# A change to a kernel

A Trainium2 kernel in Tile. Each change is traced through the code before it is run; then its result is given, and at the end why.

## The inputs

From the reference program:

~~~python
D_MODEL = 1024
BATCH = 1
SEQ = 256
DEPTH = 1
N_MEM = 256
EPS = 1e-6
NEG = -1e30
A_HEADS = 16
A_HEAD_DIM = 64
A_WIDTH = A_HEADS * A_HEAD_DIM
MOBA_BLOCK = 256
MOBA_TOPK = 3
MOBA_Q_CHUNK = 32
ROPE_THETA = 10000.0
B_HEADS = 8
B_KEY_DIM = 128
B_VAL_DIM = D_MODEL // B_HEADS
B_KEY_WIDTH = B_HEADS * B_KEY_DIM
B_VAL_WIDTH = B_HEADS * B_VAL_DIM
HGRN_CHUNK = 64
X_HEADS = 4
X_HEAD_DIM = D_MODEL // X_HEADS
FFN_HIDDEN = ((8 * D_MODEL + 3 * 256 - 1) // (3 * 256)) * 256
IN_WIDTHS = (A_WIDTH, A_WIDTH, A_WIDTH, B_KEY_WIDTH, B_KEY_WIDTH, B_VAL_WIDTH, B_VAL_WIDTH, D_MODEL, D_MODEL)
IN_WIDTH = A_WIDTH * 3 + B_KEY_WIDTH * 2 + B_VAL_WIDTH * 2 + D_MODEL * 2
DEPTH_2 = 2
N_MIXERS = 4
HEAD_DIM = 64
Q_BLOCK = 128
D_FF = 2816
NEG_2 = -1e30
FORCE = 1e9
NSA_HQ = 16
NSA_HKV = 4
CMP_BLOCK = 32
CMP_STRIDE = 16
CMP_HIDDEN = 256
SEL_BLOCK = 64
SEL_TOPK = 16
NSA_WINDOW = 512
NSA_IN = NSA_HQ * HEAD_DIM + 6 * NSA_HKV * HEAD_DIM + 3 * NSA_HQ
DIFF_H = 8
GDN_H = 8
def setup_inputs(seed=0):
    out = dict(first_inputs(seed))
    for name, value in second_inputs(seed + 1).items():
        if name != "x":
            out[name + "_2"] = value
    return out
def setup_inputs(seed=0):
    import zlib
    import numpy as np
    out = dict(_drawn_inputs(seed))
    spreads = {}
    factors = {'norm_mix_g': 3.833,
     'hgrn_norm_g': 5.602,
     'norm_x_g': 8.0,
     'norm_mem_g': 8.0,
     'norm_ffn_g': 2.885,
     'ffn1_norm_2': 4.095,
     'mix_norm_2': 2.791,
     'ffn2_norm_2': 5.061,
     'nsa_q_norm_2': 8.0,
     'nsa_k_norm_2': 8.0,
     'nsa_cmp_pos_2': 7.91,
     'diff_q_norm_2': 5.183,
     'diff_k_norm_2': 6.27,
     'diff_subln_2': 6.478}
    for name, (base, spread) in spreads.items():
        noise = np.random.default_rng([zlib.crc32(name.encode()), seed]).standard_normal(out[name].shape)
        drawn = base * np.exp(spread * noise) if base else spread * noise
        out[name] = __import__('jax').numpy.asarray(drawn.astype(out[name].dtype))
    for name, factor in factors.items():
        out[name] = (out[name] * factor).astype(out[name].dtype)
    return out
~~~

## The kernel

This version passes the check below. Parts that the changes do not touch are left out, as marked.

~~~python
# ... lines 1 to 5 stand in the diff
from concourse import mybir
from concourse._compat import with_exitstack
F32 = mybir.dt.float32
F32R = mybir.dt.float32r
I32 = mybir.dt.int32
I8 = mybir.dt.int8
AF = mybir.ActivationFunctionType
ALU = mybir.AluOpType
AX = mybir.AxisListType
P = 128
S = 256
# ... lines 17 to 21 left out
def shape_constants():
# ... lines 23 to 25 left out
    for h in HG_LEVELS:
# ... lines 27 to 29 left out
        segs.append(same & np.where(second, (j >= mid) & (j <= t), (j > t) & (j < mid)))
        sels.append(same & (j % (2 * h) < h) & (t % (2 * h) >= h))
    segs.append(j > t)
    segs.append(j <= t)
    sels.append(j == t)
# ... lines 35 to 38 left out
    for tt, st in ((0, 0), (1, 0), (1, 1)):
        d = (tt * P + rows) - (st * P + np.arange(P)[None, :])
        blocks.append(np.where(d >= 0, d.astype(np.float64), 1e30))
    ndist = -np.concatenate(blocks, 1).astype(np.float32)
# ... lines 43 to 46 left out
    for tt in range(2):
# ... lines 48 to 57 left out
    return {"c_ident": ident, "c_small": np.ascontiguousarray(small), "c_dist": np.ascontiguousarray(ndist),
            "c_cmp": np.ascontiguousarray(cmpb), "c_seg": np.ascontiguousarray(hg), "c_sel": np.ascontiguousarray(sel)}
def split_terms(value, bits, n):
    out = []
    for k in range(n):
# ... lines 63 to 65 left out
        q = 2.0 ** (e - bits + 1)
        c = math.floor(value / q) * q if k < n - 1 else value
        out.append(c)
        value -= c
    return out
# ... lines 71 to 78 stand in the diff
    cpool = pool("consts")
    rawp = pool("raw")
    splitp = pool("split")
    bigp = pool("big")
    work = pool("work")
# ... lines 84 to 92 left out
    class Feat:
# ... lines 94 to 101 left out
        def pair(self, c):
            return self.tile(c // 4)[:, c % 4:c % 4 + 2, :].rearrange("p c t -> p (c t)")
    class Tok:
# ... lines 105 to 115 left out
    def wk(shape, s, bufs, dt=F32):
        tag, bufs = ("w2k", NW2K) if s in W2K else (s, bufs)
        return work.tile(shape, dt, name=nm(s), tag=tag, bufs=bufs)
    def tn(shape, s, bufs=4, dt=F32):
        return tiny.tile(shape, dt, name=nm(s), tag=s, bufs=bufs)
    def bank(s="at"):
        tag = "S" if s in BS else "T"
        return psat.tile([P, 512], F32, name=nm(s), tag=tag, bufs=2)
    BS = {"sc", "sx", "cs", "ch", "dc"}
# ... lines 125 to 142 left out
    GC = {"norm_mix_g": 192}
# ... lines 144 to 148 left out
    def load_gains():
        row = 0
        G.memset(gr, 0.0)
        G.memset(gr2, 0.0)
# ... lines 153 to 168 left out
    def transpose_gains():
        tp = bank("gt")
        late(T.transpose(tp[:, 0:128], gr, ident))
        late(T.transpose(tp[:, 128:192], gr2[:64], ident[:64, :64]))
        late(V.tensor_copy(gcol[:, 0:192], tp[:, 0:192]))
    def rsqrt(ms, n):
        yi = tn([P, 16], "rs_y", 6, I32)[:, :n]
        t = tn([P, 16], "rs_t", 4)[:, :n]
        V.tensor_scalar(yi, ms.bitcast(I32), 1, None, op0=ALU.logical_shift_right)
        V.tensor_scalar(yi, yi, -1.0, float(0x5F3759DF), op0=ALU.mult, op1=ALU.add)
        y = yi.bitcast(F32)
        for _ in range(3):
# ... lines 181 to 186 left out
    def sumsq_half(src, tt, n, ss, pin=lambda ins: ins):
        j = wk([P, 512], "sq", 2)
        pin(SC.activation(j, src(tt, n * 512, 512), AF.Square, accum_out=ss[:, 2 * tt + n:2 * tt + n + 1]))
    def finish_rstd(ss, k=None):
        ms = tn([P, 2], "ms", 4)
# ... lines 192 to 194 left out
        k = tn([P, 2], "rstd", 8) if k is None else k
        V.tensor_copy(k, r)
        return k
    pending = []
    hold = [0]
    def defer(fn, age=1):
        pending.append([age, fn])
    def tick():
# ... lines 203 to 209 stand in the diff
    def now(fn, age=0):
        fn(lambda ins: ins)
    def transposed_pair(src, c0, hi, lo, g, when=now, age=2):
        def f(pin):
            tp = bank("xt")
            for cc in range(2):
                for tt in range(2):
                    pin(T.transpose(tp[:, cc * 256 + tt * P:cc * 256 + (tt + 1) * P],
                                    src(tt, (c0 + cc) * P, P), ident))
            if g is None:
                split_evac(tp, hi.pair(c0), lo.pair(c0))
            else:
                for cc in range(2):
                    c = c0 + cc
                    src_ps = tp[:, cc * 256:(cc + 1) * 256]
                    SC.activation(hi(c), src_ps, AF.Copy, scale=g(c))
                    V.scalar_tensor_tensor(lo(c), src_ps, g(c), f32(hi(c)), op0=ALU.mult, op1=ALU.subtract)
        when(f, age)
# ... lines 228 to 230 left out
    def split_evac(ps, hi, lo):
        SC.activation(hi, ps, AF.Copy)
        V.tensor_tensor(lo, ps, f32(hi), ALU.subtract)
    def new_xT(s):
        return Feat(s + "h", F32R), Feat(s + "l", F32R)
    def load_norm_T(src, g, s):
        hi, lo = new_xT(s)
        ss = tn([P, 4], "ss", 4)
# ... lines 239 to 243 left out
    def rows_of(w):
        return lambda k0, nk: w[k0 * P:(k0 + nk) * P, :].rearrange("(c p) n -> p c n", p=P)
    def load_weights(w, k0, nk, cols, step=4, between=None):
        raw = rawp.tile([P, 4, 512], F32, name=nm("raw"), tag="raw", bufs=NRAW)
        for k in range(0, nk, step):
            m = min(step, nk - k)
# ... lines 250 to 256 left out
    def proj(xT, w, nchunks, evac, lead=False, rows=None, pre=None, final=False):
        hi, lo = xT
        kc = w.shape[0] // P
        rows = rows or rows_of(w)
        units = [(k, min(4, kc - k)) for k in range(0, kc, 4)]
        def products(o, c, tt, h, l):
# ... lines 263 to 269 stand in the diff
            T.matmul(o, b, h, start=False, stop=(c == kc - 1))
        groups = [[n] for n in range(len(nchunks))]
        if lead and len(nchunks) > 1:
            groups = [[0, 1]] + groups[2:]
        for grp in groups:
            ps = {}
            for n in grp:
                for tt in range(2):
                    ps[n, tt] = psmm.tile([P, 512], F32, name=nm("mm"), tag="mm", bufs=4)
            for k0, nk in units:
                for n in grp:
                    early = (pre or {}).pop((k0, n), None)
# ... lines 282 to 288 stand in the diff
                        V.tensor_tensor(wl[:, :m, :wd], raw[:, c0:c0 + m, :wd], f32(wh[:, :m, :wd]), ALU.subtract)
                        parts += [(k0 + c0 + cc, wh[:, cc, :wd], wl[:, cc, :wd]) for cc in range(m)]
                        if not by_tile:
                            for c, h, l in parts:
                                for tt in range(2):
# ... lines 294 to 305 stand in the diff
                pass
    def weave(main, fill, rate=None, at=()):
        acc = 0.0
# ... lines 309 to 316 stand in the diff
    def residual(xT, w, alpha, g, s, lead=True, rows=None):
        res = {}
        ss = tn([P, 4], "ss", 4)
        def evac(n, tt, ps):
            xs = x[:, tt, n * 512:(n + 1) * 512]
            V.scalar_tensor_tensor(xs, ps, alpha, xs, op0=ALU.mult, op1=ALU.add)
            if g is None:
                nc.sync.dma_start(out[0, tt * P:(tt + 1) * P, n * 512:(n + 1) * 512], xs)
                return
            if tt == 1:
                if "x" not in res:
                    res["x"] = new_xT(s)
                transposed_half(xa, n, res["x"][0], res["x"][1], g, defer)
                if n == 1:
                    res["r"] = tn([P, 2], "rstd", 8)
# ... lines 332 to 336 left out
                defer(f)
        return proj(xT, w, cols(0, D), evac, lead, rows, final=g is None), res
    def finish(gr):
        run(gr[0])
        return (*gr[1]["x"], gr[1]["r"]) if "x" in gr[1] else None
    def ffn(xT, rs, w_in, w_out, alpha, g, s):
# ... lines 343 to 346 left out
        def evac(n, tt, ps):
# ... lines 348 to 352 left out
            if tt == 1:
                def f(pin):
                    tp = bank("ht")
                    for cc in range(2):
                        for t2 in range(2):
                            pin(T.transpose(tp[:, cc * 256 + t2 * P:cc * 256 + (t2 + 1) * P],
                                            hs[n, t2][:, cc * P:(cc + 1) * P], ident))
                    split_evac(tp, hh.pair(2 * n), hl.pair(2 * n))
                defer(f)
        run(proj((xT[0], xT[1]), w_in,
                 [[(n * 256, 256), (nF + n * 256, 256)] for n in range(nF // 256)], evac, lead=True))
        return finish(residual((hh, hl), w_out, alpha, g, s, lead=False))
    def to_T(src, blocks, dst, scale=None, age=2):
        def part(b):
            def f(pin):
                tp = bank("tT")
                for i in range(2):
                    for tt in range(2):
                        pin(T.transpose(tp[:, i * 256 + tt * P:i * 256 + (tt + 1) * P], src(b + i, tt), ident))
                SC.activation(dst(b), tp, AF.Copy, scale=1.0 if scale is None else scale)
            return f
        for b in range(0, blocks, 2):
            defer(part(b), age)
    def segment_norm(ps2, rs, nseg, extra=None):
        w = nseg * 64
        ss = tn([P, 2, nseg], "sseg", 3)
        for tt in range(2):
# ... lines 380 to 383 left out
        V.tensor_scalar(sf, sf, 1.0 / 64, EPS, op0=ALU.mult, op1=ALU.add)
        r = rsqrt(sf, 2 * nseg).rearrange("p (t s) -> p t s", t=2)
        for tt in range(2):
            if extra is None:
                V.tensor_scalar(r[:, tt, :], r[:, tt, :], rs[:, tt:tt + 1], None, op0=ALU.mult)
# ... lines 389 to 407 stand in the diff
        flip[0] ^= 1
        if flip[0]:
            SC.activation(dst, src, AF.Copy)
        else:
            V.tensor_copy(dst, src)
    def act_copy(dst, src):
        SC.activation(dst, src, AF.Copy)
    def transpose_p(p, evac=evac_copy):
# ... lines 416 to 422 stand in the diff
    pre = {(0, 0): load_weights(rows_of(w_in), 0, 4, cols(2048, 2560)[0], 1, lambda: nc.sync.dma_start(
        x[:, :, 256:512], xsrc[:, :, 256:512]))}
    nc.sync.dma_start(x[:, :, 512:1024], xsrc[:, :, 512:1024])
    xT1 = xT1h, xT1l = new_xT("x1")
    g1 = lambda c: gc("norm_mix_g", c)
    tp = bank("gt")
    T.transpose(tp[:, 0:8], gr0, ident[:8, :8])
    V.tensor_copy(gcol[:, 192:200], tp[:, 0:8])
    transposed_half(xa, 0, xT1h, xT1l, g1)
# ... lines 432 to 440 stand in the diff
            sumsq_half(xa, tt, n, ss1, late)
    rs1 = finish_rstd(ss1)
    posf = cpool.tile([P, 2], F32, name="posf")
    late(V.tensor_copy(posf, pos_i))
    ang = wk([P, 2, 32], "ang", 1)
    for tt in range(2):
        late(V.tensor_scalar(ang[:, tt, :], freq, posf[:, tt:tt + 1], None, op0=ALU.mult))
# ... lines 448 to 451 left out
        V.tensor_scalar(kk, kk, MAGIC, MAGIC, op0=ALU.add, op1=ALU.subtract)
# ... lines 453 to 458 left out
    SC.activation(cs, ang, AF.Sin, scale=0.5)
# ... lines 460 to 462 left out
    for tt in range(2):
# ... lines 464 to 466 left out
    qTa, kTa, va = Feat("qTa"), Feat("kTa"), Tok("va")
    roped = {}
    def evac_qkv(n, tt, ps):
        if n < 2:
            SC.activation(va(tt, n * 512, 512), ps, AF.Copy, scale=rs1[:, tt:tt + 1])
# ... lines 472 to 481 left out
        G.tensor_tensor(qr, ta.rearrange("p h f -> p (h f)"), tb.rearrange("p h two f -> p (h two f)"), ALU.add)
        roped[n, tt] = qr
        if tt == 1:
            dst = (qTa, kTa)[kind]
            c0 = 4 * half
            to_T(lambda i, t2: roped[n, t2][:, i * P:(i + 1) * P], 4,
                 lambda b: dst.pair(c0 + b), age=3)
    evac_1.append(evac_qkv)
    ndist = cpool.tile([P, 384], F32, name="ndist")
    nc.gpsimd.dma_start(ndist, A["c_dist"])
    load_gains()
    lbl = [big([P, D], F32, "lbl") for _ in range(2)]
# ... lines 494 to 497 left out
    st0 = big([P, 1024], F32, "segf")
    nc.gpsimd.dma_start(st0, A["c_seg"][:, 0:1024])
    st1 = wk([P, P], "ax", 2)
    nc.gpsimd.dma_start(st1, A["c_seg"][:, 1024:1152])
    sel = cpool.tile([P, 1024], I8, name="sel")
# ... lines 503 to 509 stand in the diff
    late(V.tensor_tensor(lbl[0], lbl[0], lbl[1], ALU.subtract))
    SC.activation(lbl[0], lbl[0], AF.Tanh, scale=0.5)
    V.tensor_scalar(lc, lbl[0], -0.25, 0.25, op0=ALU.mult, op1=ALU.add)
    late(SC.activation(seg, st0, AF.Copy))
# ... lines 514 to 520 stand in the diff
        V.tensor_tensor(gx[:, i:i + 1], gc("nsa_q"), gc("nsa_k", i), ALU.mult)
    V.tensor_tensor(gx[:, 3:4], gc("diff_q"), gc("diff_k"), ALU.mult)
    V.tensor_scalar(gx[:, 4:5], gc("diff_subln_2"), 1.0 - LAM_INIT, None, op0=ALU.mult)
    V.tensor_tensor(gx[:, 8:16], gcol[:, GC["final_norm_g"]:GC["final_norm_g"] + 8],
                    gcol[:, GC["ffn1_norm_2"]:GC["ffn1_norm_2"] + 8], ALU.mult)
# ... lines 526 to 548 stand in the diff
    for a in amats:
        G.memset(a, 0.0)
    ssb = tn([P, 2, 8], "ssb", 1)
    yTh, yTl = new_xT("yb")
    ga = Tok("ga")
    def silu_tanh(ps, tt, dst):
        th = wk([P, 512], "th", 2)
        SC.activation(th, ps, AF.Tanh, scale=rsh[:, tt:tt + 1])
        z = wk([P, 512], "zz", 2)
        SC.activation(z, ps, AF.Copy, scale=rs1[:, tt:tt + 1])
        V.scalar_tensor_tensor(dst, th, 1.0, z, op0=ALU.add, op1=ALU.mult)
# ... lines 560 to 565 left out
        V.scalar_tensor_tensor(g, g, 1.0, ps, op0=ALU.add, op1=ALU.mult)
    class Hgrn:
# ... lines 568 to 570 left out
        def project(self):
            for c, f in ((4096, self.evac_f), (3072, self.evac_q), (5120, self.evac_i), (6144, self.evac_og)):
                if c == 4096:
                    self.fg = big([P, 2, 512], F32, "fg")
                    self.kT = big([P, 4, S], F32, "kTb")
                elif c == 3072:
                    self.qT = big([P, 4, S], F32, "qTb")
# ... lines 578 to 581 left out
                yield from proj(xT1, w_in, [[(c + self.n * 512, 512)]], f)
        def heads(self):
# ... lines 584 to 590 left out
            for hh_ in range(4):
                yield from self.head(hh_)
            self.finish()
        def evac_f(self, _, tt, ps):
            cs_ = slice(self.n * 512, (self.n + 1) * 512)
# ... lines 596 to 601 left out
            if tt == 1:
                to_T(lambda i, t2: self.tok["f", t2][:, i * P:(i + 1) * P], 4,
                     lambda b: self.kT[:, b:b + 2, :].rearrange("p c t -> p (c t)"), scale=-1.0)
        def evac_q(self, _, tt, ps):
# ... lines 606 to 608 left out
            if tt == 1:
                to_T(lambda i, t2: self.tok["q", t2][:, i * P:(i + 1) * P], 4,
                     lambda b: self.qT[:, b:b + 2, :].rearrange("p c t -> p (c t)"),
                     scale=0.5 * 128 ** -0.5)
        def evac_i(self, _, tt, ps):
            SC.activation(self.v[:, tt, :], ps, AF.Copy, scale=rs1[:, tt:tt + 1])
        def evac_og(self, _, tt, ps):
            silu_tanh(ps, tt, self.og[:, tt, :])
        def head(self, hh_):
            hd = 4 * self.n + hh_
            cs_ = slice(hh_ * P, (hh_ + 1) * P)
            qT, kT = self.qT[:, hh_, :], self.kT[:, hh_, :]
            e = [big([P, 4, 2, P], F32, "E") for _ in range(2)]
            r = [big([P, 4, 2, P], F32, "R") for _ in range(2)]
            for b in range(2):
                for tt in range(2):
                    ps = bank("dc")
                    parts = [(0, 512, 0)] if b == 0 else [(0, 384, 512), (384, 512, 896 + 128 * tt)]
                    for (a0, a1, m0) in parts:
                        m = seg1 if m0 == 1024 else seg[:, m0:m0 + a1 - a0]
                        T.matmul(ps[:, a0:a1], self.lfh[:, tt, cs_], m, start=True, stop=False)
                        T.matmul(ps[:, a0:a1], self.lfl[:, tt, cs_], m, start=False, stop=True)
                    SC.activation(e[b][:, :, tt, :], ps.rearrange("p (l t) -> p l t", l=4), AF.Exp)
            for l, h in enumerate(HG_LEVELS):
                ev = e[l // 4][:, l % 4].rearrange("p t (b two h) -> p (t b) two h", two=2, h=h)
                rv = r[l // 4][:, l % 4].rearrange("p t (b two h) -> p (t b) two h", two=2, h=h)
                qv = qT.rearrange("p (b two h) -> p b two h", two=2, h=h)
                kv = kT.rearrange("p (b two h) -> p b two h", two=2, h=h)
                V.tensor_tensor(rv[:, :, 1, :], ev[:, :, 1, :], qv[:, :, 1, :], ALU.mult)
                V.tensor_tensor(rv[:, :, 0, :], ev[:, :, 0, :], kv[:, :, 0, :], ALU.mult)
            V.tensor_tensor(r[1][:, 3, 0, :], e[1][:, 3, 0, :], kT[:, 0:P], ALU.mult)
            V.tensor_tensor(r[1][:, 3, 1, :], e[1][:, 3, 1, :], qT[:, P:2 * P], ALU.mult)
            yield
            am = amats[hd % 2]
            for l2 in range(4):
                ps = bank("am")
                for i in range(2):
                    l = 2 * l2 + i
                    for tt in range(2):
                        o = ps[:, i * 256 + tt * P:i * 256 + (tt + 1) * P]
                        if l < 7:
                            rr = r[l // 4][:, l % 4, tt, :]
                            T.matmul(o, rr, rr, start=True, stop=True)
                        else:
                            T.matmul(o, kT[:, tt * P:(tt + 1) * P], qT[:, tt * P:(tt + 1) * P], start=True, stop=True)
# ... lines 654 to 657 left out
            ps = bank("ax")
            T.matmul(ps[:, 0:P], r[1][:, 3, 0, :], r[1][:, 3, 1, :], start=True, stop=True)
            ax = wk([P, P], "ax", 2)
            SC.activation(ax, ps[:, 0:P], AF.Copy)
            o = bank("ob")
            T.matmul(o[:, 0:P], am[:, 0, :], self.v[:, 0, cs_], start=True, stop=True)
            T.matmul(o[:, P:2 * P], ax, self.v[:, 0, cs_], start=True, stop=False)
            T.matmul(o[:, P:2 * P], am[:, 1, :], self.v[:, 1, cs_], start=False, stop=True)
# ... lines 666 to 670 left out
            yield
        def finish(self):
            n = self.n
            ms = tn([P, 2, 4], "msd", 2)
# ... lines 675 to 678 left out
                yv = self.og[:, tt, :].rearrange("p (h v) -> p h v", v=P)
                V.tensor_tensor(yv, yv, rb[:, tt * 4:tt * 4 + 4, None].to_broadcast([P, 4, P]), ALU.mult)
            transposed_half(lambda tt, a, w: self.og[:, tt, a % 512:a % 512 + w], n, yTh, yTl,
                            lambda c: gc("hgrn_norm_g", c))
    hg0 = Hgrn(0)
# ... lines 684 to 690 stand in the diff
        yield from proj(xT1, w_in, cols(7168, 8192), evac_gate(ga))
        yield from proj((oTah, oTal), A["w_br_attn"][0], cols(0, D), evac_ya)
        yield from hg1.project()
    weave(hg0.heads(), fill0(), 1.25)
# ... lines 695 to 701 left out
    def evac_kv(n, tt, ps):
# ... lines 703 to 706 left out
        SC.activation(kt, ps, AF.Copy, scale=rsm[:, tt:tt + 1])
        tokk["m", n, tt] = kt
        if tt == 1:
            to_T(lambda i, t2: tokk["m", n, t2][:, i * P:(i + 1) * P], 4,
                 lambda b: kTm.pair(4 * n + b))
    gb = Tok("gb")
    kv = proj((mTh, mTl), A["wkv_x"][0], cols(0, 2048), evac_kv)
# ... lines 714 to 720 stand in the diff
    def evac_yb(n, tt, ps):
        g = gb(tt, n * 512, 512)
        V.scalar_tensor_tensor(g, g, 1.0, ps, op0=ALU.add, op1=ALU.mult)
        V.tensor_tensor(g, g, ga(tt, n * 512, 512), ALU.add)
        if tt == 1:
# ... lines 726 to 733 stand in the diff
        V.tensor_scalar(qt, ps, rsx[:, tt:tt + 1], 1.0 / 16, op0=ALU.mult, op1=ALU.mult)
        tokk["x", n, tt] = qt
        if tt == 1:
            to_T(lambda i, t2: tokk["x", n, t2][:, i * P:(i + 1) * P], 4,
# ... lines 738 to 745 stand in the diff
            ps = bank("sx")
            for tt in range(2):
                for dc in range(2):
                    T.matmul(ps[:, tt * S:(tt + 1) * S], qTm(2 * h + dc)[:, tt * P:(tt + 1) * P],
                             kTm(2 * h + dc), start=(dc == 0), stop=(dc == 1))
            nb = tn([P, 2], "nb", 6)
            V.tensor_reduce(nb, ps.rearrange("p (t m) -> p t m", t=2), AX.X, ALU.max, negate=True)
            p = wk([P, 2, S], "px", 2)
            sm = tn([P, 2], "sum", 6)
            for tt in range(2):
                SC.activation(p[:, tt, :], ps[:, tt * S:(tt + 1) * S], AF.Exp, bias=nb[:, tt:tt + 1],
                              accum_out=sm[:, tt:tt + 1])
            ri = tn([P, 2], "ri", 6)
            V.reciprocal(ri, sm)
            for tt in range(2):
                V.tensor_scalar(p[:, tt, :], p[:, tt, :], ri[:, tt:tt + 1], None, op0=ALU.mult)
            tp = bank("tx")
            for st in range(2):
                for tt in range(2):
                    T.transpose(tp[:, st * S + tt * P:st * S + (tt + 1) * P], p[:, tt, st * P:(st + 1) * P], ident)
            pT = wk([P, 2, S], "pTx", 2)
            act_copy(pT.rearrange("p s t -> p (s t)"), tp)
            o = bank("oxp")
            for dc in range(2):
                for st in range(2):
                    T.matmul(o[:, dc * S:(dc + 1) * S], vm(st, h * 256 + dc * P, P), pT[:, st, :],
                             start=(st == 0), stop=(st == 1))
            split_evac(o, oxh.pair(2 * h), oxl.pair(2 * h))
            yield
    def fillx():
        yield from qx
        flush()
        yield from kv
# ... lines 779 to 781 left out
        yield from wo
    weave(attn_x(), fillx(), 2.0)
# ... lines 784 to 786 left out
    x1h, x1l, rsn = ffn((xfh, xfl), rsf, A["w_ffn_in"][0], A["w_ffn_out"][0], 1.0,
                        lambda c: gx[:, 8 + c:9 + c], "xn")
    flush()
    ss = tn([P, 4], "ss", 4)
    for tt in range(2):
# ... lines 792 to 797 left out
    rsA = tn([P, 2], "rstd", 8)
# ... lines 799 to 804 left out
    gates = cpool.tile([P, 2, 4, 2, 2, 3], F32, name="gates")
    rs2h = tn([P, 2], "rs2h", 1)
# ... lines 807 to 810 left out
    qTn = Feat("qTn")
    zc, psz, kTs, vsw = {}, {}, {}, {}
    def seg_T(ps2, nseg, dup, r2, dst, scale=None):
        zt = []
        for tt in range(2):
# ... lines 816 to 824 left out
            zt.append(z)
        to_T(lambda i, t2: zt[t2][:, i * P:(i + 1) * P], 4, dst, scale=scale, age=3)
    def evac_nsa(n, tt, ps):
        psz[n, tt] = ps
        if n == 0:
# ... lines 830 to 832 left out
            if tt == 1:
                for b in range(4):
                    tp = bank("kc")
                    for t2 in range(2):
                        T.transpose(tp[:, t2 * P:(t2 + 1) * P], zc[t2][:, b * P:(b + 1) * P], ident)
# ... lines 838 to 843 left out
        elif n in (2, 3, 4):
            br = min(n - 2, 1)
            if n != 3:
                if tt == 0:
                    vsw[br] = wk([P, 2, 256], "vsw", 2)
                v0 = 256 if n == 2 else 0
                SC.activation(vsw[br][:, tt, :], ps[:, v0:v0 + 256], AF.Copy, scale=rs[:, tt:tt + 1])
            else:
                if tt == 0:
                    V.tensor_scalar(rs2h, rs, 0.5, None, op0=ALU.mult)
                gv = gates[:, tt].rearrange("p h m r k -> p (h m r k)")
                SC.activation(gv, ps[:, 256:304], AF.Tanh, scale=rs2h[:, tt:tt + 1])
                V.tensor_scalar(gv, gv, 0.5, 0.5, op0=ALU.mult, op1=ALU.add)
            if tt == 1 and n != 4:
                ps2 = [psz[n, t2][:, 0:256] for t2 in range(2)]
                kT = kTs[br] = big([P, 4, S], F32, "kTs")
                seg_T(ps2, 4, True, segment_norm(ps2, rs, 4),
                      lambda b: kT[:, b:b + 2, :].rearrange("p c t -> p (c t)"), scale=gx[:, br + 1:br + 2])
        elif tt == 1:
            m = 0 if n == 1 else 1
            ps2 = [psz[n, t2] for t2 in range(2)]
            seg_T(ps2, 8, False, segment_norm(ps2, rs, 8, inv16[:, 8 * m:8 * m + 8]), lambda b: qTn.pair(4 * m + b))
    qcols = [[(hk * 256 + m * 128, 128) for hk in range(4)] for m in range(2)]
    nsa_in = proj((xh, xl), nw, [[(1024, 512)], qcols[0], [(1536, 512)], [(2048, 256), (2560, 48)], [(2304, 256)],
                                 qcols[1]], evac_nsa, lead=True)
    cmp = {}
    def load_w1(kv, k):
        r = big([P, 4, 256], F32, "w1")
        nc.sync.dma_start(r, A["nsa_cmp_w1_2"][0, kv, k * 512:(k + 1) * 512, :].rearrange("(c p) n -> p c n", p=P))
        return r
    def compress(w1):
        w2 = wk([P, 2, 2, 64], "w2", 1)
        xb = []
        for kv, src in enumerate((kc2, vc2)):
            nc.gpsimd.dma_start(w2[:, kv], A["nsa_cmp_w2_2"][0, kv].rearrange("(c p) n -> p c n", p=P))
            z = big([P, 16, 4, 16], F32, "xb")
            V.memset(z[:, :, :, 15], 0.0)
            pc = GC["pos"] + kv * 16
            for h in range(4):
                V.tensor_tensor(z[:, :, h, 0:15],
                                bass.AP(tensor=src.tensor, offset=src.offset + h * S,
                                        ap=[src.ap[0], [2, 16], [16, 15]]),
                                gcol[:, pc:pc + 16, None].to_broadcast([P, 16, 15]), ALU.add)
            xb.append(z)
        ph = bank("ch")
        for c in range(16):
            for kv in range(2):
                T.matmul(ph[kv * 64:(kv + 1) * 64, 0:256], xb[kv][:, c].rearrange("p h n -> p (h n)"),
                         w1[kv][c // 4][:, c % 4, :], start=(c == 0), stop=(c == 15))
        yield
# ... lines 894 to 897 left out
        V.tensor_scalar(t, t, 0.044715, 1.0, op0=ALU.mult, op1=ALU.add)
        V.tensor_tensor(t, t, u, ALU.mult)
        SC.activation(t, t, AF.Tanh, scale=math.sqrt(2.0 / math.pi))
        V.scalar_tensor_tensor(u, t, 1.0, u, op0=ALU.add, op1=ALU.mult)
        yield
        tp = bank("cht")
        for hc in range(2):
            T.transpose(tp[:, hc * P:(hc + 1) * P], u[:, hc * P:(hc + 1) * P], ident)
# ... lines 906 to 909 left out
        po = bank("co")
        for kv in range(2):
            for hc in range(2):
                T.matmul(po[:, kv * 64:kv * 64 + 64], hT[:, hc, kv].rearrange("p h n -> p (h n)"), w2[:, kv, hc, :],
                         start=(hc == 0), stop=(hc == 1))
        ss = tn([P, 1], "ssc", 1)
# ... lines 916 to 922 left out
        vcB = cmp["v"] = wk([P, 4, 64], "vcB", 1)
        V.memset(vcB, 0.0)
        for hk in range(4):
            V.tensor_scalar(vcB[hk * 32:hk * 32 + 32, hk, :], po[hk * 32:hk * 32 + 32, 64:128], 0.5, None, op0=ALU.mult)
        yield
        tp = bank("kct")
        T.transpose(tp[:, 0:P], kn, ident)
        kcB = cmp["k"] = wk([P, 4, 2, 16], "kcB", 1)
        V.memset(kcB, 0.0)
        for par in range(2):
            r = slice(par * 64, par * 64 + 64)
            SC.activation(kcB[r, :, par, :], tp[r, 0:P].rearrange("p (h n) -> p h n", n=32)[:, :, 0:16], AF.Copy,
                          scale=gx[r, 0:1])
    def compressed_branch(m):
        psc = bank("cs")
        for tt in range(2):
            for hk in range(4):
                c0 = (tt * 4 + hk) * 32
                T.matmul(psc[:, c0:c0 + 32], qTn(4 * m + hk)[:, tt * P:(tt + 1) * P],
                         cmp["k"][:, hk].rearrange("p r n -> p (r n)"), start=True, stop=True)
        sc_ = wk([P, 16, 16], "cse", 1)
        scf = sc_.rearrange("p a n -> p (a n)")
        V.tensor_tensor(sc_.rearrange("p (t a) n -> p t a n", t=2),
                        psc[:, 0:256].rearrange("p (t a n) -> p t a n", t=2, a=8),
                        slope[:, None, 8 * m:8 * m + 8, None].to_broadcast([P, 2, 8, 16]), ALU.mult)
        V.tensor_tensor(scf, scf, cmpb[:, m * 256:(m + 1) * 256], ALU.add)
        mx = tn([P, 16], "cmx", 1)
        V.tensor_reduce(mx, sc_, AX.X, ALU.max)
        V.tensor_scalar(mx, mx, -1e29, None, op0=ALU.max)
        V.tensor_tensor(sc_, sc_, mx[:, :, None].to_broadcast([P, 16, 16]), ALU.subtract)
        SC.activation(scf, scf, AF.Exp)
        V.tensor_reduce(mx, sc_, AX.X, ALU.add)
        V.tensor_scalar(mx, mx, 0.5, None, op0=ALU.max)
        V.reciprocal(mx, mx)
        mv = mx.rearrange("p (t h r) -> p t h r", t=2, h=4)
        V.tensor_tensor(mv, mv, gates[:, :, :, m, :, 0], ALU.mult)
        V.tensor_tensor(pcp[:, :, :, :, 0:16].rearrange("p r t h n -> p (t h) r n"),
                        sc_.rearrange("p (a r) n -> p a r n", r=2),
                        mx.rearrange("p (a r) -> p a r", r=2)[:, :, :, None].to_broadcast([P, 8, 2, 16]), ALU.mult)
        tp = bank("pct")
        for par in range(2):
            for tt in range(2):
                T.transpose(tp[:, par * 256 + tt * P:par * 256 + (tt + 1) * P],
                            pcp[:, par, tt].rearrange("p h n -> p (h n)"), ident)
        pcT = wk([P, 2, S], "pTx", 2)
        V.tensor_copy(pcT.rearrange("p r t -> p (r t)"), tp)
        return pcT
    pcp = wk([P, 2, 2, 4, 32], "pcp", 1)
# ... lines 971 to 1032 stand in the diff
    xh, xl, rs = ffn((xh, xl), rs, A["ffn1_w_in_2"][1], A["ffn1_w_out_2"][1], 0.5,
                     lambda c: gc("mix_norm_2", 8 + c), "xd")
    lam = wk([P, 4, 64], "lam", 1)
    nc.gpsimd.dma_start(lam, A["diff_lambda_2"][0].rearrange("l d -> (l d)").partition_broadcast(P)
                        .rearrange("p (l d) -> p l d", l=4))
    ls = tn([P, 4], "ls", 1)
    jl = wk([P, 64], "jl", 1)
    for i in range(2):
        late(V.scalar_tensor_tensor(jl, lam[:, 2 * i, :], 1.0, lam[:, 2 * i + 1, :], op0=ALU.mult, op1=ALU.mult,
                                    accum_out=ls[:, i:i + 1]))
    SC.activation(ls[:, 2:4], ls[:, 0:2], AF.Exp)
    nlam = tn([P, 1], "nlam", 1)
    V.tensor_tensor(nlam, ls[:, 3:4], ls[:, 2:3], ALU.subtract)
    V.tensor_scalar(nlam, nlam, -LAM_INIT, None, op0=ALU.add)
    qTd, kTd, vd = Feat("qTd"), Feat("kTd"), Tok("vd")
    def evac_diff(n, tt, ps):
# ... lines 1049 to 1052 left out
        elif tt == 1:
            ps2 = [psz["d", n, t2] for t2 in range(2)]
            if kind == 0:
                seg_T(ps2, 8, False, segment_norm(ps2, rs, 8, inv8[:, 8 * h:8 * h + 8]), lambda b: qTd.pair(4 * h + b))
            else:
                seg_T(ps2, 8, False, segment_norm(ps2, rs, 8), lambda b: kTd.pair(4 * h + b), scale=gx[:, 3:4])
    dchunks = ((0, 0), (0, 2), (0, 1), (1, 0), (1, 1), (1, 2))
    diff_in = proj((xh, xl), A["diff_w_in_2"][0], [[(k * 1024 + h * 512, 512)] for h, k in dchunks], evac_diff,
                   lead=True)
    odh, odl = new_xT("od")
# ... lines 1063 to 1080 stand in the diff
            T.matmul(o[:, P:2 * P], pT[:, 256:384], vd(1, h * P, P), start=False, stop=True)
            for tt in range(2):
                j = wk([P, P], "ax", 2)
                SC.activation(j, o[:, tt * P:(tt + 1) * P], AF.Square, accum_out=ssd[:, tt, h:h + 1])
            act_copy(ob.both(h * P, P), o[:, 0:2 * P].rearrange("p (t c) -> p t c", t=2))
            if h % 2:
                ms = tn([P, 2, 2], "msd2", 2)
                V.tensor_scalar(ms, ssd[:, :, h - 1:h + 1], 1.0 / P, EPS, op0=ALU.mult, op1=ALU.add)
                rd = rsqrt(ms.rearrange("p t h -> p (t h)"), 4)
                ov = ob.both((h - 1) * P, 2 * P).rearrange("p t (h v) -> p t h v", v=P)
# ... lines 1091 to 1109 stand in the diff
NRAW = 3
NSPLIT = 3
NW2K = 11
_INS = ["x", "mem", "positions", "norm_mix_g", "w_in", "hgrn_lb_logits", "hgrn_norm_g", "w_br_attn", "w_br_hgrn",
        "w_out", "norm_x_g", "norm_mem_g", "wq_x", "wkv_x", "wo_x", "norm_ffn_g", "w_ffn_in", "w_ffn_out",
# ... lines 1115 to 1118 left out
def build(nc, inputs):
    import concourse.tile as _tile
# ... lines 1121 to 1130 left out
def kernel(**inputs):
    import concourse.bacc as _bacc
    from concourse.bass_utils import run_bass_kernel_spmd as _run
# ... lines 1134 to 1137 left out
~~~

## The check

Each version is built for the chip and then run in the instruction-level simulator with its race detector on. The run must end, and the outputs must be finite and agree with the reference within bounds. A version can fail by a data race, a semaphore race, a deadlock, NaN or inf, wrong values, a read of memory that it has not written, or a refusal by the build. The simulator fills memory that was never written with NaN and refuses most reads of bytes that still belong to an earlier tile. Tile gives a tile its slot at its first write; tiles of one tag take their slots in the order in which the code first writes them, while other ready work may be reordered; a deadlock over slots is found when the kernel is built. The race detector takes semaphore waits and drains, with what follows from them, as order. Queue order serves between TensorE's matmuls and transposes, except in the row-tile case below; on another engine it does not order a compute instruction's write after an earlier compute instruction's read, whatever the distance. It also counts as data races, when nothing orders them, two engines on one PSUM bank and 32-partition quadrant, reads included; two matmuls from different row tiles of one tiling mode into one bank and quadrant; and two Pool instructions in which different Q7 cores both read or both write the same 16 partitions, the cores being counted from each operand's start partition. A wait on an engine's compute instruction covers its earlier compute instructions. Most reads of SBUF or PSUM bytes last written under another tensor's name are refused, padding included.

## Change 1, to the kernel above

~~~diff
--- before.py
+++ after.py
@@ -1,5 +1,6 @@
 import math
 from contextlib import ExitStack
+from itertools import islice
 import numpy as np
 import concourse.bass as bass
 import concourse.tile as tile
@@ -71,8 +72,17 @@
 @with_exitstack
 def tile_kernel(ctx: ExitStack, tc: tile.TileContext, A, out):
     nc = tc.nc
-    V, SC, G, T = nc.vector, nc.scalar, nc.gpsimd, nc.tensor
+    V, SC, G = nc.vector, nc.scalar, nc.gpsimd
     late = tc.keep_in_program_order
+    class Tensor:
+        strict = False
+        def matmul(self, *a, **k):
+            ins = nc.tensor.matmul(*a, **k)
+            return late(ins) if self.strict else ins
+        def transpose(self, *a):
+            ins = nc.tensor.transpose(*a)
+            return late(ins) if self.strict else ins
+    T = Tensor()
     def pool(name, bufs=1, space=None):
         kw = {} if space is None else {"space": space}
         return ctx.enter_context(tc.tile_pool(name=name, bufs=bufs, **kw))
@@ -203,7 +213,7 @@
         for p in pending:
             p[0] -= 1
         if pending and pending[0][0] <= 0:
-            pending.pop(0)[1](late)
+            pending.pop(0)[1]((lambda ins: ins) if T.strict else late)
     def flush():
         while pending:
             pending.pop(0)[1](lambda ins: ins)
@@ -263,7 +273,7 @@
             a = hi(c)[:, tt * P:(tt + 1) * P]
             b = lo(c)[:, tt * P:(tt + 1) * P]
             first = T.matmul(o, a, h, start=(c == 0), stop=False)
-            if hold[0]:
+            if hold[0] and not T.strict:
                 late(first)
                 hold[0] -= 1
             T.matmul(o, a, l, start=False, stop=False)
@@ -282,7 +292,8 @@
                     raw, wd = early or load_weights(rows, k0, nk, nchunks[n])
                     by_tile = final and n == grp[-1] and k0 + nk == kc
                     parts = []
-                    for c0, m in [(0, 1), (1, 1), (2, 2)] if early else [(c, min(2, nk - c)) for c in range(0, nk, 2)]:
+                    sizes = [(0, 1), (1, 1), (2, 2)] if early else [(c, min(2, nk - c)) for c in range(0, nk, 2)]
+                    for i, (c0, m) in enumerate(sizes):
                         wh = splitp.tile([P, 2, 512], F32R, name=nm("wh"), tag="wh", bufs=NSPLIT)
                         wl = splitp.tile([P, 2, 512], F32R, name=nm("wl"), tag="wl", bufs=NSPLIT)
                         SC.activation(wh[:, :m, :wd], raw[:, c0:c0 + m, :wd], AF.Copy)
@@ -294,12 +305,17 @@
                                     products(ps[n, tt][:, :wd], c, tt, h, l)
                             parts = []
                             tick()
+                        if i < len(sizes) - 1:
+                            yield "part"
                     if k0 + nk == kc:
                         for tt in range(2):
                             for c, h, l in parts:
                                 products(ps[n, tt][:, :wd], c, tt, h, l)
                             evac(n, tt, ps[n, tt])
                     yield
+    def unit(g):
+        while next(g, None) == "part":
+            pass
     def run(*gens):
         for g in gens:
             for _ in g:
@@ -309,8 +325,15 @@
         for i, _ in enumerate(main):
             acc += at.count(i + 1) if rate is None else rate
             while acc >= 1.0:
+                unit(fill)
+                acc -= 1.0
+        run(fill)
+    def weave_parts(main, fill, after):
+        T.strict = True
+        for i, _ in enumerate(main):
+            for _ in range(after[i] if i < len(after) else 0):
                 next(fill, None)
-                acc -= 1.0
+        T.strict = False
         run(fill)
     def cols(lo_, hi_, step=512):
         return [[(c, min(step, hi_ - c))] for c in range(lo_, hi_, step)]
@@ -389,19 +412,39 @@
             else:
                 V.scalar_tensor_tensor(r[:, tt, :], r[:, tt, :], rs[:, tt:tt + 1], extra, op0=ALU.mult, op1=ALU.mult)
         return r
-    def softmax_causal(qT, kT, bias, mscale):
-        ps = bank("sc")
-        T.matmul(ps[:, 0:128], qT[:, 0:128], kT[:, 0:128], start=True, stop=True)
-        T.matmul(ps[:, 128:384], qT[:, 128:256], kT[:, 0:256], start=True, stop=True)
+    BLOCKS = ((0, 128), (128, 384))
+    def scores_pair(q, k):
+        banks = [bank("sc") for _ in range(2)]
+        for tt, (a, b) in enumerate(BLOCKS):
+            for h2 in (1, 0):
+                r = slice(h2 * 64, h2 * 64 + 64)
+                T.matmul(banks[h2][:, a:b], q[r, tt * P:(tt + 1) * P], k[r, 0:(tt + 1) * P], start=True, stop=True)
+        return banks
+    def softmax_causal(ps, bias, mscale):
         p = wk([P, 384], "p", 4)
         nb = tn([P, 2], "nb", 6)
         sm = tn([P, 2], "sum", 6)
-        for tt, (a, b) in enumerate(((0, 128), (128, 384))):
+        for tt, (a, b) in enumerate(BLOCKS):
             V.tensor_tensor_reduce(p[:, a:b], ps[:, a:b], bias[:, a:b], -mscale, BIG, ALU.add, ALU.min,
                                    nb[:, tt:tt + 1])
             SC.activation(p[:, a:b], p[:, a:b], AF.Exp, scale=-1.0, bias=nb[:, tt:tt + 1],
                           accum_out=sm[:, tt:tt + 1])
         return p, sm
+    def scale_rows(p, r):
+        for tt, (a, b) in enumerate(BLOCKS):
+            V.tensor_scalar(p[:, a:b], p[:, a:b], r[:, tt:tt + 1], None, op0=ALU.mult)
+    def pipeline(n, soft, trans, apply):
+        ps = {0: soft(0)}
+        yield
+        pTs = {}
+        for i in range(n + 1):
+            if i < n:
+                pTs[i] = trans(i, ps.pop(i))
+            if i + 1 < n:
+                ps[i + 1] = soft(i + 1)
+            if i:
+                apply(i - 1, pTs.pop(i - 1))
+            yield
     flip = [0]
     tokk = {}
     def evac_copy(dst, src):
@@ -416,7 +459,7 @@
         tp = bank("pT")
         for b in range(3):
             T.transpose(tp[:, b * P:(b + 1) * P], p[:, b * P:(b + 1) * P], ident)
-        pT = wk([P, 384], "pT", 3)
+        pT = wk([P, 384], "pT", 4)
         evac(pT, tp[:, 0:384])
         return pT
     w_in = A["w_in"][0]
@@ -432,9 +475,9 @@
     evac_1 = []
     qkv = proj(xT1, w_in, [[(c, 512)] for c in (2048, 2560, 0, 1024, 512, 1536)], lambda *a: evac_1[0](*a), lead=True,
                pre=pre)
-    next(qkv)
+    unit(qkv)
     transposed_half(xa, 1, xT1h, xT1l, g1)
-    next(qkv)
+    unit(qkv)
     ss1 = tn([P, 4], "ss", 4)
     for n in range(2):
         for tt in range(2):
@@ -503,7 +546,7 @@
     st2 = big([P, 1024], I32, "seli")
     nc.gpsimd.dma_start(st2, A["c_sel"])
     for _ in range(4):
-        next(qkv)
+        unit(qkv)
     causal = cpool.tile([P, 384], F32, name="causal")
     late(V.tensor_scalar(causal, ndist, -1e29, -1e30, op0=ALU.is_le, op1=ALU.mult))
     lc = big([P, D], F32, "lc")
@@ -514,7 +557,7 @@
     late(SC.activation(seg1, st1, AF.Copy))
     late(V.tensor_copy(sel, st2))
     for _ in range(2):
-        next(qkv)
+        unit(qkv)
     transpose_gains()
     gx = cpool.tile([P, 16], F32, name="gx")
     for i in range(3):
@@ -526,23 +569,26 @@
     flush()
     oTah, oTal = new_xT("oa")
     def attn_a():
-        for pair in range(8):
+        def soft(pair):
             if pair == 4:
                 flush()
-            o = bank("o")
-            for h2 in range(2):
-                r = slice(h2 * 64, h2 * 64 + 64)
-                h = 2 * pair + h2
-                p, sm = softmax_causal(qTa(pair)[r], kTa(pair)[r], causal, 0.125)
+            ps = []
+            for bk in scores_pair(qTa(pair), kTa(pair)):
+                p, sm = softmax_causal(bk, causal, 0.125)
                 ri = tn([P, 2], "ri", 6)
                 V.reciprocal(ri, sm)
-                V.tensor_scalar(p[:, 0:128], p[:, 0:128], ri[:, 0:1], None, op0=ALU.mult)
-                V.tensor_scalar(p[:, 128:384], p[:, 128:384], ri[:, 1:2], None, op0=ALU.mult)
-                pT = transpose_p(p)
-                T.matmul(o[r, 0:256], va(0, h * 64, 64), pT[:, 0:256], start=True, stop=False)
-                T.matmul(o[r, 128:256], va(1, h * 64, 64), pT[:, 256:384], start=False, stop=True)
-                yield
+                scale_rows(p, ri)
+                ps.append(p)
+            return ps
+        def apply(pair, pTs):
+            o = bank("o")
+            for st, (a, b) in enumerate(((0, 256), (256, 384))):
+                for h2 in range(2):
+                    h = 2 * pair + h2
+                    T.matmul(o[h2 * 64:h2 * 64 + 64, a // 2:256], va(st, h * 64, 64), pTs[h2][:, a:b],
+                             start=(st == 0), stop=(st == 1))
             split_evac(o[:, 0:256], oTah(pair), oTal(pair))
+        yield from pipeline(8, soft, lambda _, ps: [transpose_p(p) for p in ps], apply)
     rsh = cpool.tile([P, 2], F32, name="rsh")
     V.tensor_scalar(rsh, rs1, 0.5, None, op0=ALU.mult)
     amats = [cpool.tile([P, 2, P], F32, name=f"amat{i}") for i in range(2)]
@@ -684,7 +730,7 @@
     def fill_a():
         yield from qkv
         yield from hg0.project()
-    weave(attn_a(), fill_a(), 0.6)
+    weave_parts(attn_a(), fill_a(), [3, 2, 3, 2, 3, 2, 3, 2, 1, 0])
     flush()
     hg1 = Hgrn(1)
     def fill0():
@@ -714,7 +760,7 @@
     def fill1():
         yield from proj(xT1, w_in, cols(8192, 9216), evac_gate(gb))
         for _ in range(4):
-            next(kv)
+            unit(kv)
             yield
     weave(hg1.heads(), fill1(), 1.0)
     merTh, merTl = new_xT("mg")
@@ -726,8 +772,8 @@
             transposed_half(gb, n, merTh, merTl, None, defer)
     run(proj((yTh, yTl), A["w_br_hgrn"][0], cols(0, D), evac_yb, lead=True))
     xxh, xxl, rsx = finish(residual((merTh, merTl), A["w_out"][0], 0.5, lambda c: gc("norm_x_g", c), "xx"))
-    next(kv)
-    next(kv)
+    unit(kv)
+    unit(kv)
     qTm = Feat("qTm")
     def evac_qx(n, tt, ps):
         qt = wk([P, 512], "tok", 4)
@@ -738,8 +784,8 @@
                  lambda b: qTm.pair(4 * n + b))
     oxh, oxl = new_xT("ox")
     qx = proj((xxh, xxl), A["wq_x"][0], cols(0, D), evac_qx)
-    next(qx)
-    next(qx)
+    unit(qx)
+    unit(qx)
     flush()
     def attn_x():
         for h in range(4):
@@ -971,62 +1017,57 @@
     V.memset(pcp, 0.0)
     onh, onl = new_xT("on")
     def attn_n(m):
-        pcT = None
-        for hk in range(4):
-            o = bank("on")
-            for br in range(2):
-                vv = vsw[br]
-                pTs = []
+        os, pc = {}, []
+        def soft(j):
+            hk, br = divmod(j, 2)
+            ps = []
+            for par, bk in enumerate(scores_pair(qTn(4 * m + hk), kTs[br][:, hk, :])):
+                p, sm = softmax_causal(bk, ndist, 2.0 ** (-8.0 * (4 * hk + 2 * m + par + 1) / 16))
+                ri = tn([P, 2], "ri", 6)
+                V.reciprocal(ri, sm)
+                V.tensor_tensor(ri, ri, gates[:, :, hk, m, par, 1 + br], ALU.mult)
+                scale_rows(p, ri)
+                ps.append(p)
+            return ps
+        def apply(j, pTs):
+            hk, br = divmod(j, 2)
+            if br == 0:
+                os[hk] = bank("on")
+            o = os[hk]
+            for st, (a, b) in enumerate(((0, 256), (256, 384))):
                 for par in range(2):
-                    i = 4 * hk + 2 * m + par
-                    r = slice(par * 64, par * 64 + 64)
-                    p, sm = softmax_causal(qTn(4 * m + hk)[r], kTs[br][r, hk, :], ndist, 2.0 ** (-8.0 * (i + 1) / 16))
-                    ri = tn([P, 2], "ri", 6)
-                    V.reciprocal(ri, sm)
-                    V.tensor_tensor(ri, ri, gates[:, :, hk, m, par, 1 + br], ALU.mult)
-                    V.tensor_scalar(p[:, 0:128], p[:, 0:128], ri[:, 0:1], None, op0=ALU.mult)
-                    V.tensor_scalar(p[:, 128:384], p[:, 128:384], ri[:, 1:2], None, op0=ALU.mult)
-                    pTs.append(transpose_p(p, act_copy))
-                    if par == 0:
-                        yield
-                for st, (a, b) in enumerate(((0, 256), (256, 384))):
-                    for par in range(2):
-                        r = slice(par * 64, par * 64 + 64)
-                        T.matmul(o[r, a // 2:256], vv[:, st, hk * 64:(hk + 1) * 64], pTs[par][:, a:b],
-                                 start=(br == 0 and st == 0), stop=False)
-                yield
-            if pcT is None:
-                pcT = compressed_branch(m)
-            for par in range(2):
-                r = slice(par * 64, par * 64 + 64)
-                T.matmul(o[r, 0:256], cmp["v"][:, hk, :], pcT[:, par, :], start=False, stop=True)
-            split_evac(o[:, 0:256], onh(4 * m + hk), onl(4 * m + hk))
+                    T.matmul(o[par * 64:par * 64 + 64, a // 2:256], vsw[br][:, st, hk * 64:(hk + 1) * 64],
+                             pTs[par][:, a:b], start=(br == 0 and st == 0), stop=False)
+            if j == 0:
+                pc.append(compressed_branch(m))
+            if br:
+                for par in range(2):
+                    T.matmul(o[par * 64:par * 64 + 64, 0:256], cmp["v"][:, hk, :], pc[0][:, par, :],
+                             start=False, stop=True)
+                split_evac(o[:, 0:256], onh(4 * m + hk), onl(4 * m + hk))
+        yield from pipeline(8, soft, lambda _, ps: [transpose_p(p, act_copy) for p in ps], apply)
     def steps(g, n):
         for _ in range(n):
-            next(g)
+            unit(g)
     w1 = [[], []]
     for k in range(4):
         for kv_ in range(2):
             w1[kv_].append(load_w1(kv_, k))
-        next(nsa_in)
+        unit(nsa_in)
     steps(nsa_in, 2)
     flush()
     cg = compress(w1)
     for _ in range(4):
         next(cg, None)
-        next(nsa_in)
+        unit(nsa_in)
     next(cg, None)
     flush()
-    weave(attn_n(0), nsa_in, at=(4, 16))
+    weave_parts(attn_n(0), nsa_in, [1, 0, 1, 0, 1, 0, 1, 0, 0, 0])
     flush()
     w_o = A["nsa_w_out_2"][0]
     out_g, out_r = residual((onh, onl), w_o, 1.0, lambda c: gc("ffn2_norm_2", c), "xb",
                             rows=lambda k0, nk: w_o.rearrange("(h g p) n -> g p h n", g=2, p=P)[k0 // 4])
-    def part(g, n):
-        for _ in range(n):
-            next(g)
-            yield
-    weave(attn_n(1), part(out_g, 2), at=(8, 16))
+    weave_parts(attn_n(1), islice(out_g, 4), [1, 0, 0, 1, 0, 0, 1, 0, 0, 1])
     xh, xl, rs = finish((out_g, out_r))
     xh, xl, rs = ffn((xh, xl), rs, A["ffn2_w_in_2"][0], A["ffn2_w_out_2"][0], 0.5,
                      lambda c: gc("ffn1_norm_2", 8 + c), "xc")
@@ -1063,18 +1104,20 @@
     ob = Tok("obd")
     ssd = tn([P, 2, 8], "ssd", 1)
     def attn_d(n):
-        for h in range(4 * n, 4 * n + 4):
-            p0, s0 = softmax_causal(qTd(h)[0:64], kTd(h)[0:64], ndist, 2.0 ** -(h + 1))
-            p1, s1 = softmax_causal(qTd(h)[64:128], kTd(h)[64:128], ndist, 2.0 ** -(h + 1))
+        def soft(i):
+            h = 4 * n + i
+            (p0, s0), (p1, s1) = [softmax_causal(bk, ndist, 2.0 ** -(h + 1)) for bk in scores_pair(qTd(h), kTd(h))]
             r0 = tn([P, 2], "ri", 6)
             V.reciprocal(r0, s0)
             r1_ = tn([P, 2], "ri", 6)
             V.reciprocal(r1_, s1)
             V.tensor_scalar(r1_, r1_, nlam, None, op0=ALU.mult)
-            for tt, (a, b) in enumerate(((0, 128), (128, 384))):
-                V.tensor_scalar(p1[:, a:b], p1[:, a:b], r1_[:, tt:tt + 1], None, op0=ALU.mult)
+            scale_rows(p1, r1_)
+            for tt, (a, b) in enumerate(BLOCKS):
                 V.scalar_tensor_tensor(p0[:, a:b], p0[:, a:b], r0[:, tt:tt + 1], p1[:, a:b], op0=ALU.mult, op1=ALU.add)
-            pT = transpose_p(p0, V.tensor_copy)
+            return p0
+        def apply(i, pT):
+            h = 4 * n + i
             o = bank("od")
             T.matmul(o[:, 0:P], pT[:, 0:128], vd(0, h * P, P), start=True, stop=True)
             T.matmul(o[:, P:2 * P], pT[:, 128:256], vd(0, h * P, P), start=True, stop=False)
@@ -1091,19 +1134,13 @@
                 V.tensor_tensor(ov, ov, rd.rearrange("p (t h) -> p t h", t=2)[:, :, :, None].to_broadcast([P, 2, 2, P]),
                                 ALU.mult)
                 transposed_pair(ob, h - 1, odh, odl, lambda c: gx[:, 4:5], defer, 2 if h == 7 else 3)
-            yield
+        yield from pipeline(4, soft, lambda _, p: transpose_p(p, V.tensor_copy), apply)
     steps(diff_in, 6)
     flush()
-    weave(attn_d(0), diff_in, 1.25)
+    weave_parts(attn_d(0), diff_in, [3, 2, 2, 2, 1, 0])
     flush()
     out_g, out_r = residual((odh, odl), A["diff_w_out_2"][0], 1.0, lambda c: gc("ffn2_norm_2", 8 + c), "xe")
-    def last_part(g):
-        next(g)
-        yield
-        hold[0] = 2
-        next(g)
-        yield
-    weave(attn_d(1), last_part(out_g), 0.25)
+    weave_parts(attn_d(1), islice(out_g, 4), [1, 1, 1, 1, 0, 0])
     xh, xl, rs = finish((out_g, out_r))
     ffn((xh, xl), rs, A["ffn2_w_in_2"][1], A["ffn2_w_out_2"][1], 0.5, None, "out")
 NBIG = 20
~~~

### Trace

1. Hunks in order.
 - `islice` is imported.
 - `T` becomes a wrapper that pins matmuls and transposes while `strict` is set.
 - `tick` drops its own pin, and the `hold` pin is skipped, while strict.
 - `proj` yields `"part"` between weight parts; `unit` swallows these.
 - `weave` uses `unit`; `weave_parts` counts single parts.
 - `scores_pair` takes two "S" banks and interleaves the row tiles; `softmax_causal` takes a bank.
 - `pipeline` staggers softmax, transposes and products; "pT" goes from 3 to 4 buffers.
 - Every `next` on a projection becomes `unit`.
 - `attn_a`, `attn_n` and `attn_d` are rewritten on `pipeline`, with new fill lists.
 - `last_part` and its `hold[0] = 2` go; `islice(out_g, 4)` replaces it.

2. Wrapper. Printed callers use `T.matmul` with keywords and `T.transpose` positionally, and both signatures accept that. If `late` returned None, the only use of a returned matmul is `late(first)`, guarded by `not T.strict`. In `tick` the strict case passes an identity, so nothing is pinned twice there. No fault.

3. `scores_pair`: can two row tiles meet in one bank? `banks[h2]` gives rows 0-63 bank 0 and rows 64-127 bank 1, each its own "S" tile. Each writes columns 0:128, then 128:384, with start and stop both true, so clearing the bank's bits loses no sum. On the next pair a slot is reused only after the Vector reads of the old tile, and those waited for its matmuls. Closed by `banks[h2][:, a:b]`.

4. `apply` in `attn_a`. For st=0 the matmuls write `o[0:64, 0:256]` and `o[64:128, 0:256]` with start. For st=1, `a // 2` = 128, so they write `128:256` from `pTs[h2][:, 256:384]`, without start. The Trainium skill's PSUM page says a first matmul clears bits only in the quadrants it writes. The halves are quadrants 0-1 and 2-3, so the groups do not disturb each other.

5. Slots in `pipeline(8)`. Trip 0: trans(0) makes two pT, soft(1) two p. Trip 1: trans(1) makes pT three and four, soft(2) follows, apply(0) frees two. Trip 8: apply(7) only. The peak is four pT against `"pT", 4`; p stays within four. In `attn_n`, "on" holds one "T" bank from apply(2hk) to apply(2hk+1); transposes and "pct" pass through the other. "cs" comes after soft(2), whose "S" banks the Vector reductions release. The extra 1536 bytes of pT cannot be set against a total, as several tiles are left out.

6. `attn_a` fill. qkv has 12 units and 8 are spent, leaving 4 units or 8 nexts. The list `[3, 2, 3, 2, ...]` has given 10 nexts after four yields. soft(4) runs before the fifth yield and starts with `flush()`. The last qkv evacuation was next 8, so qTa and kTa for pairs 4 to 7 are emitted in time.

7. `attn_n` fill. nsa_in has 12 units; 4 + 2 + 4 are spent, leaving 2 units or 4 nexts, which `[1, 0, 1, 0, 1, 0, 1, 0, 0, 0]` supplies. Gates, `vsw` and `kTs` come from chunks 2 to 4, all emitted earlier. For m=1, `islice(out_g, 4)` covers the two units with k0=0, which read onh(0..3), written in `attn_n(0)`. onh(4..7) are written directly by `split_evac` inside `apply`, before `finish`. That order holds.

8. `attn_d(0)`. diff_in has 12 units with 6 spent, leaving 12 nexts; the list gives 10 and `run(fill)` the rest. `flush()` follows, so the deferred transposes for heads 1 and 3 write odh(0..3).

9. `attn_d(1)`: are odh(4..7) written before `out_g` reads them? They come only from `transposed_pair(ob, h - 1, odh, odl, ..., defer, 2 if h == 7 else 3)`, queued in `pending` and emitted by `tick` or `flush`. No `flush` stands between `weave_parts(attn_d(1), ...)` and `finish((out_g, out_r))`, so the ticks must do it. `tick()` stands after the products of each part.

10. Old order as a measure: four yields at rate 0.25 put both out_g units after all four heads. Pending was h5 age 3 and h7 age 2. Two units of two parts gave four ticks: (2,1), (1,0), h5 popped at the third, h7 at the fourth. The k0=4 units came next, so the ages fitted exactly.

11. New order, `pipeline(4)`, six yields, `[1, 1, 1, 1, 0, 0]`:
 - yield 0, after soft(0): next 1, a tick on an empty queue.
 - yield 1, trans(0), soft(1): next 2, empty tick.
 - yield 2, trans(1), soft(2), apply(0) with h=4, which defers nothing: next 3, empty tick.
 - yield 3, trans(2), soft(3), apply(1) with h=5 deferring age 3: next 4, a tick to age 2.
 - yield 4, apply(2), h=6: no next.
 - yield 5, apply(3), h=7 deferring age 2: no next.

 `run(fill)` finds the islice exhausted. Pending is h5 age 2 and h7 age 2.

12. `finish` runs out_g from unit (k0=4, n=0). `final` is false because g is given, so `by_tile` is false. Part 0 emits products for c=4 and 5: `a = hi(c)[:, ...]` and `b = lo(c)[:, ...]` read odh(4), odl(4) and their neighbours. Only then does a tick bring the ages to (1,1). Part 1 reads odh(6), odh(7); its tick brings h5 to 0 and emits its transposes. h7 pops one tick later, in unit (k0=4, n=1). All of n=0's k0=4 matmuls thus precede, in code, the first write of odh(4..7).

13. Could a hidden line emit them? `run` and `finish` are printed and hold no flush, and the proj lines before the first product show no tick. The body of `load_weights` is partly left out and `Feat`'s allocation is unseen; neither has a printed reason to drain `pending`. Dependencies follow code order, so the reads are ordered before the writes, not after.

14. Weighing. The printed lines force matmuls to read the second half of odh/odl, fresh tiles, before anything writes them. This holds on every schedule. It should surface as a read of unwritten bytes or of another tile's data in the slot, with NaN or a build complaint as less likely faces. The other places closed, apart from the space total. Expected is a failure by reading unwritten memory.

Verdict before the run: it reads memory that it has not written, or goes out of bounds (chance of passing: 5 in 100).

### Result

The version read memory that it had not written, or went out of bounds.

~~~text
RuntimeError: Attempt to read data for sbuf tensor odh2730_12968 (id: 2174) accessed memory that's potentially conflicting with
  - hh2309_11068 (line 102, id: 1829)
~~~

## Trying a fix

Steps 9 to 12 found it: odh2730_12968 (id 2174) fits the second-half odh tile, read by the k0=4 products before any transpose writes it. Its bytes still belong to hh2309_11068 (line 102, id 1829). The queue must drain before `finish((out_g, out_r))`.

~~~diff
--- before.py
+++ after.py
@@ -1142,4 +1142,5 @@
     out_g, out_r = residual((odh, odl), A["diff_w_out_2"][0], 1.0, lambda c: gc("ffn2_norm_2", 8 + c), "xe")
     weave_parts(attn_d(1), islice(out_g, 4), [1, 1, 1, 1, 0, 0])
+    flush()
     xh, xl, rs = finish((out_g, out_r))
     ffn((xh, xl), rs, A["ffn2_w_in_2"][1], A["ffn2_w_out_2"][1], 0.5, None, "out")
~~~

`flush()` emits the transposes of h=5 and h=7, so odh(4..7) and odl(4..7) are written before the k0=4 products read them. `finish` then starts with an empty queue, as in the old order, so the residual's own deferrals keep their ticks. No tile is added. The remaining risk is a fault in the last feed-forward part, which the stopped run never reached; it looks small. Chance of passing: 88 in 100.

The patched version passed the check.

The pass confirms that emitting both queued entries before `finish` is enough; the patched version was not run on a chip. It cures the fault and keeps the new part list. It gives up projection parts between those two sets of transposes in code. "The queue must drain before" is too strong: h=7's entry could wait for the tick after the c=4 and 5 products. An alternative place is the part list and the ages.

## Why change 1 failed

The deciding rule is that a read depends only on writes that stand before it in the code. Deferring a function does not put its writes there; only a `tick()` or a `flush()` does. The order follows from the printed code, and the refusal of another tile's bytes comes from the check.

In the passing kernel the rate 0.25 protected these lines. A chip would multiply stale data and return wrong values.

The trace in hindsight. Steps 9 to 12 decided it: step 9 found no flush, step 11 counted the ages left, and step 12 placed the reads. Recounted, these hold.

Step 13 rested on left-out lines, `load_weights` and the tile allocation of `Feat`; the failing run shows that nothing there drained `pending` in time. Step 5 left the space total open; the build got past it. The trace named no second fault, and the patched version showed none.

To carry over. When a change moves where filler parts run relative to deferred writes, count for each entry the ticks from its own defer to the first read of what it writes. Set them against its age and the entries ahead of it, since a tick takes at most one entry and only from the front. A `flush()` in between settles it.
